# A change to a kernel

A Trainium2 kernel in Tile. Each change is traced through the code before it is run; then its result is given, and at the end why.

## The inputs

From the reference program:

~~~python
D_MODEL = 1024
BATCH = 1
SEQ = 128
DEPTH = 2
DEC_BATCH = 1
DEC_SEQ = 512
PAST_LEN = 128
GRID_W = 64
N_BRANCH = 4
BRANCH_W = D_MODEL // 2
SSM_GROUP = 16
SSM_GROUPS = BRANCH_W // SSM_GROUP
SSM_STATE = 64
FFT_GROUPS = 4
FFT_GW = BRANCH_W // FFT_GROUPS
MLA_HEADS = 8
NOPE_DIM = 64
ROPE_DIM = 32
V_DIM = BRANCH_W // MLA_HEADS
QK_DIM = NOPE_DIM + ROPE_DIM
Q_RANK = 3 * D_MODEL // 8
KV_RANK = D_MODEL // 4
ROPE_THETA = 10000.0
CONV_W = 3
D_FF = -(-8 * D_MODEL // (3 * 256)) * 256
Q_BLOCK = 128
EPS = 1e-6
OFF_SSM = 0
OFF_FFT = OFF_SSM + BRANCH_W
OFF_CQ = OFF_FFT + BRANCH_W
OFF_CKV = OFF_CQ + Q_RANK
OFF_KPE = OFF_CKV + KV_RANK
OFF_CONV = OFF_KPE + ROPE_DIM
IN_COLS = OFF_CONV + 3 * BRANCH_W
kernel_name = 'hybrid_diffusion_trunk_step'
~~~

The reference program's inputs, by name, type and shape:

~~~text
x_prompt: float32 [1, 128, 1024]
x_sample: float32 [1, 512, 1024]
cache_ckv: float32 [1, 2, 128, 256]
cache_kpe: float32 [1, 2, 128, 32]
state_ssm: float32 [1, 2, 2, 32, 64, 2]
c: float32 [1, 1024]
c_ctx: float32 [1024]
norm_mix_g: float32 [2, 1024]
norm_ffn_g: float32 [2, 1024]
w_ada: float32 [2, 1024, 6144]
b_ada: float32 [2, 6144]
w_in: float32 [2, 1024, 3232]
q_a_norm_g: float32 [2, 384]
kv_a_norm_g: float32 [2, 256]
w_uq: float32 [2, 384, 768]
w_ukv: float32 [2, 256, 1024]
q_norm_g: float32 [2, 96]
k_norm_g: float32 [2, 96]
ssm_lam_re: float32 [2, 2, 32, 64]
ssm_lam_im: float32 [2, 2, 32, 64]
ssm_log_dt: float32 [2, 2, 32]
ssm_b_re: float32 [2, 2, 32, 64, 16]
ssm_b_im: float32 [2, 2, 32, 64, 16]
ssm_c_re: float32 [2, 2, 32, 16, 64]
ssm_c_im: float32 [2, 2, 32, 16, 64]
ssm_d: float32 [2, 512]
w_glu: float32 [2, 512, 512]
conv_w: float32 [2, 3, 512]
w_branch: float32 [2, 4, 512, 1024]
w_gate: float32 [2, 1024, 4096]
b_gate: float32 [2, 4096]
w_out: float32 [2, 1024, 1024]
w_ffn_in: float32 [2, 1024, 5632]
w_ffn_out: float32 [2, 2816, 1024]
~~~

## The kernel

This version passes the check below. Parts that the changes do not touch are left out, as marked.

~~~python
import math
from contextlib import ExitStack
import numpy as np
import concourse.bass as bass
import concourse.tile as tile
from concourse import mybir
F32 = mybir.dt.float32
F32R = mybir.dt.float32r
AF = mybir.ActivationFunctionType
ALU = mybir.AluOpType
AX = mybir.AxisListType
PSUM = bass.MemoryType.PSUM
DRAM = bass.MemoryType.DRAM
L = 2
D = 1024
KD = 8
LAT = 512
CTX = 128
NT = LAT + CTX
HALF = NT // 2
NF = 22
NH = 8
EPS = 1e-6
TWO_PI = 2.0 * math.pi
ROUND = 12582912.0
FFN_ROUNDS = [(0, 8), (8, 16), (16, 22)]
V_GMIX, V_GFFN, V_BADA, V_BGATE, V_QA, V_KVA, V_GQ, V_GK, V_CONV, V_DSK, NV = (
    0, 8, 16, 64, 96, 99, 101, 102, 103, 115, 123)
def _tokens():
    lat = np.array([k * 8 + s for s in range(8) for k in range(64)])
    ctx = np.array([k * 8 + s for s in range(8) for k in range(16)])
    return lat, ctx
def _rope_cols():
    r = np.concatenate([np.arange(0, 32, 2), np.arange(1, 32, 2)])
    rs = np.concatenate([np.arange(1, 32, 2), np.arange(0, 32, 2)])
    return r, rs
def _constants():
    lat, ctx = _tokens()
# ... lines 39 to 41 left out
    inv = 10000.0 ** (-np.arange(8) / 8.0)
    ang = np.concatenate([(pos // 64)[:, None] * inv, (pos % 64)[:, None] * inv], -1)
    cos, sin = np.ones((NT, 16)), np.zeros((NT, 16))
    cos[:LAT], sin[:LAT] = np.cos(ang)[lat], np.sin(ang)[lat]
# ... lines 46 to 72 left out
    c["id16"] = i16
    return {k: np.ascontiguousarray(v, np.float32) for k, v in c.items()}
def _tiles(w):
    kt, n = w.shape[0] // 128, w.shape[1] // 128
    return w.reshape(kt, 128, n, 128).transpose(2, 1, 0, 3)
def _cols(v):
    return v.reshape(-1, 128).T
def pack(I):
    lat, ctx = _tokens()
# ... lines 82 to 88 left out
    wi = I["w_in"]
    conv = [1696 + a * 512 + i * 128 + np.arange(128) for i in range(4) for a in (0, 2, 1)]
    cols = np.concatenate([np.arange(1408, 1664), np.arange(1024, 1408), np.arange(0, 1024)] + conv)
    o["win"] = np.stack([_tiles(wi[l][:, cols]) for l in range(L)])
    pe = np.concatenate([1664 + r, 1664 + rs])
    o["wkpe"] = wi[:, :, pe].reshape(L, KD, 128, 64).transpose(0, 2, 1, 3)
    hq = np.concatenate([h * 96 + np.concatenate([np.arange(64), 64 + r, 64 + rs]) for h in range(NH)])
    o["wuq"] = np.stack([_tiles(I["w_uq"][l][:, hq]).reshape(4, 2, 128, 3, 128).transpose(0, 2, 1, 3, 4)
                         for l in range(L)])
    hk = np.concatenate([h * 128 + np.arange(64) for h in range(NH)])
    kv = I["w_ukv"].reshape(L, 2, 128, 1024)
    o["wuk"] = kv[..., hk].transpose(0, 2, 1, 3)
# ... lines 101 to 130 left out
    o["kpec"] = np.concatenate([I["cache_kpe"][0][..., r], I["cache_kpe"][0][..., rs]], -1)
    dp = lambda a: a.transpose(0, 1, 3, 2).reshape(L, 128, 32)
    ldt = np.broadcast_to(I["ssm_log_dt"][:, :, None, :], (L, 2, 64, 32)).reshape(L, 128, 32)
    o["lam"] = np.stack([dp(I["ssm_lam_re"]), dp(I["ssm_lam_im"]), ldt], 2)
    bt = lambda a: a.transpose(0, 1, 3, 2, 4).reshape(L, 128, 32, 16)
    o["sb"] = np.stack([bt(I["ssm_b_re"]), bt(I["ssm_b_im"])], 2)
    ct = lambda a: a.transpose(0, 1, 4, 2, 3).reshape(L, 128, 32, 16)
    o["sc"] = np.stack([ct(I["ssm_c_re"]), ct(I["ssm_c_im"])], 2)
    o["h0"] = I["state_ssm"][0].transpose(0, 1, 3, 4, 2).reshape(L, 128, 2, 32)
    return {k: np.ascontiguousarray(v, np.float32) for k, v in o.items()}
OUTS = {"yT": (128, KD, NT), "ockv": (L, 128, 2, CTX), "okpe": (L, 32, CTX), "ossm": (L, 128, 32, 2)}
def unpack(R):
# ... lines 143 to 152 left out
    kpe[0][:, ctx] = t
    ssm = R["ossm"].reshape(L, 2, 64, 32, 2).transpose(0, 1, 3, 2, 4)[None]
    return yp, ys, ckv, kpe, np.ascontiguousarray(ssm)
class Program:
    def __init__(self, tc, A, O, taps=None):
        self.tc, self.nc, self.A, self.O, self.taps = tc, tc.nc, A, O, taps or {}
        self.n = 0
    def nm(self, s):
        self.n += 1
        return f"{s}_{self.n}"
    def tap(self, name, ap):
        if name in self.taps:
            self.nc.gpsimd.dma_start(out=self.taps[name], in_=ap)
    def t(self, pool, shape, tag, dt=F32, bufs=None):
        kw = {} if bufs is None else {"bufs": bufs}
        return pool.tile(shape, dt, name=self.nm(tag), tag=tag, **kw)
    def split(self, hi, lo, src):
        self.nc.scalar.copy(out=hi, in_=src)
        self.nc.vector.tensor_sub(out=lo, in0=src, in1=hi.bitcast(F32))
    def weights(self, dram, n):
        nc = self.nc
        with self.tc.high_priority():
            raw = self.t(self.wp, [128, 1024], "wraw", bufs=3)
            nc.sync.dma_start(out=raw[:, :n], in_=dram)
            hi = self.t(self.wp, [128, 1024], "whi", F32R, bufs=3)
            lo = self.t(self.wp, [128, 1024], "wlo", F32R, bufs=3)
            self.split(hi[:, :n], lo[:, :n], raw[:, :n])
        return hi, lo
    def main_ps(self):
        return self.t(self.ps, [128, 2, 512], "main", bufs=2)
    def side_ps(self):
        return self.t(self.ps, [128, 2, 512], "side", bufs=2)
    def gemm(self, ps, w, w0, wstep, m, xs, kts):
        nc = self.nc
        hi, lo = w
        for i, k in enumerate(kts):
            a = w0 + i * wstep
            xh, xl = xs[k]
            for t, (ww, xx) in enumerate(((hi, xh), (hi, xl), (lo, xh))):
                for h in range(2):
                    nc.tensor.matmul(ps[:m, h, :HALF], ww[:, a:a + m], xx[:, h * HALF:(h + 1) * HALF],
                                     start=(i == 0 and t == 0), stop=(i == len(kts) - 1 and t == 2))
    def chunk(self, dram, kt, xs, m=128):
        w = self.weights(dram.rearrange("p k m -> p (k m)"), kt * m)
        ps = self.main_ps()
        self.gemm(ps, w, 0, m, m, xs, range(kt))
        return ps
    def mean_rstd(self, pool, sqs, count, tag):
        nc = self.nc
# ... lines 202 to 218 left out
        nc.vector.reciprocal(out=r, in_=s2.rearrange("p a b -> p (a b)"))
        return r
    def norm(self, pool, x, A, B):
        nc = self.nc
        sqs = []
        for k in range(KD):
            sq = self.t(pool, [128, NT], "nsq", bufs=4)
            nc.scalar.activation(out=sq, in_=x[k], func=AF.Square)
            sqs.append(sq)
        r = self.mean_rstd(pool, sqs, D, "nt")
        xs = []
        for k in range(KD):
            t = self.t(pool, [128, NT], "nt")
            nc.vector.tensor_mul(out=t, in0=x[k], in1=r)
            f = self.t(pool, [128, NT], "nt")
            for s, (a, b) in enumerate(((0, LAT), (LAT, NT))):
                nc.scalar.activation(out=f[:, a:b], in_=t[:, a:b], func=AF.Identity,
                                     scale=A[:, k, s:s + 1], bias=B[:, k, s:s + 1])
            xh = self.t(self.xp, [128, NT], "xh", F32R)
            xl = self.t(self.xp, [128, NT], "xl", F32R)
            self.split(xh, xl, f)
            xs.append((xh, xl))
        return xs
    def setup(self, ctx):
        nc, tc, A = self.nc, self.tc, self.A
        pool = lambda name, **k: ctx.enter_context(tc.tile_pool(name=name, **k))
        self.cp = pool("const", bufs=1)
        self.xp = pool("xn", bufs=KD)
        self.wp = pool("w", bufs=3)
        self.ps = pool("ps", bufs=2, space=PSUM)
        self.dp = pool("dram", bufs=1, space=DRAM)
        cp = self.cp
        def const(name, shape):
            t = cp.tile(shape, F32, name=name)
            nc.scalar.dma_start(out=t, in_=A[name])
            return t
        self.cond = const("cond", [128, KD, 2])
        self.vec = []
        for l in range(L):
            v = cp.tile([128, NV], F32, name=f"vec{l}")
            nc.scalar.dma_start(out=v, in_=A["vec"][l])
            self.vec.append(v)
        self.selt = const("selt", [128, 2])
        self.ident = const("ident", [128, 128])
        self.tq = const("tq", [128, NT])
        self.tk = const("tk", [128, 6, 64])
        self.cs = const("cs", [128, 256])
        self.selq = const("selq", [128, 2, 32])
        self.id16 = const("id16", [128, 16])
        self.ones = cp.tile([128, 32], F32, name="ones")
        nc.vector.memset(self.ones, 1.0)
        self.c32 = cp.tile([128, 128], F32, name="c32")
        nc.vector.memset(self.c32, 1.0 / 32.0)
        self.eps = cp.tile([128, 1], F32, name="eps")
        nc.vector.memset(self.eps, EPS)
        self.halfpi = cp.tile([128, 1], F32, name="halfpi")
        nc.vector.memset(self.halfpi, math.pi / 2)
        self.scond = cp.tile([128, KD, 32], F32, name="scond")
        nc.gpsimd.memset(self.scond, 0.0)
        nc.scalar.activation(out=self.scond[:, :, 0:2], in_=self.cond, func=AF.Silu)
        self.ada = [cp.tile([128, 48, 2], F32, name=f"ada{l}") for l in range(L)]
        self.mod = [cp.tile([128, 2, KD, 2], F32, name=f"mod{l}") for l in range(L)]
        d = lambda name, shape: self.dp.tile(shape, F32, name=name)
        self.d_et = [d(f"d_et{l}", [8, 128, 2, 4, 128]) for l in range(L)]
        self.d_f = [d(f"d_f{l}", [8, 128, 2, 4, 128]) for l in range(L)]
        self.d_k = [d(f"d_k{l}", [32, 16, 240]) for l in range(L)]
        self.d_r = [d(f"d_r{l}", [4, 128, 2, 8, 81]) for l in range(L)]
        self.d_mag = [d(f"d_mag{l}", [128, 32]) for l in range(L)]
        self.d_u = [d(f"d_u{l}", [32, 8, 16, 80]) for l in range(L)]
        self.d_y = [d(f"d_y{l}", [4, 128, 8, 80]) for l in range(L)]
        self.d_br = [[d(f"d_br{l}{k}", [4, 128, NT]) for k in range(3)] for l in range(L)]
        self.d_x = d("d_x", [KD, 128, NT])
    def modulation(self, pool, l, f0, f1):
        nc = self.nc
        pt = self.side_ps()
        for n in range(f0 // 2, f1 // 2):
            pm = self.main_ps()
            for g in range(2):
                with self.tc.high_priority():
                    raw = self.t(self.wp, [128, 1024], "wraw", bufs=3)
                    nc.sync.dma_start(out=raw, in_=self.A["wada"][l, n, g].rearrange("p k m -> p (k m)"))
                for j in range(4):
                    nc.tensor.matmul(pm[32 * j:32 * j + 32, 0, :256], self.scond[:, 4 * g + j, :],
                                     raw[:, 256 * j:256 * j + 256], start=(g == 0), stop=(g == 1),
                                     tile_position=(0, 32 * j))
            s = self.t(pool, [128, 256], "adas", bufs=1)
            nc.scalar.copy(out=s, in_=pm[:, 0, :256])
            for i in range(2):
                f = 2 * n + i - f0
                nc.tensor.matmul(pt[:, 0, 2 * f:2 * f + 2], s[:, 128 * i:128 * i + 128], self.selt,
                                 start=True, stop=True)
        m = f1 - f0
        nc.vector.tensor_add(out=self.ada[l][:, f0:f1, :],
                             in0=pt[:, 0, :2 * m].rearrange("p (f s) -> p f s", s=2),
                             in1=self.vec[l][:, V_BADA + f0:V_BADA + f1].unsqueeze(2).to_broadcast([128, m, 2]))
    def scale_cols(self, l, which):
        nc = self.nc
        sc = self.ada[l][:, 8 + 24 * which:16 + 24 * which, :]
        v0 = (V_GMIX, V_GFFN)[which]
        out = self.mod[l][:, which]
        g = self.vec[l][:, v0:v0 + 8].unsqueeze(2).to_broadcast([128, KD, 2])
        nc.vector.tensor_scalar_add(out=out, in0=sc, scalar1=1.0)
        nc.vector.tensor_mul(out=out, in0=out, in1=g)
        return out
    def latents(self, pool, l, xs):
        nc, A, v = self.nc, self.A, self.vec[l]
        def low_rank(n, c0, gcol):
            raw, sq = [], []
            for i in range(n):
                ps = self.chunk(A["win"][l, c0 + i], KD, xs)
                f = self.t(pool, [128, NT], "at")
                nc.scalar.copy(out=f.rearrange("p (a b) -> p a b", a=2), in_=ps[:, :, :HALF])
                q = self.t(pool, [128, NT], "at")
                nc.scalar.activation(out=q.rearrange("p (a b) -> p a b", a=2), in_=ps[:, :, :HALF], func=AF.Square)
                raw.append(f)
                sq.append(q)
            r = self.mean_rstd(pool, sq, 128 * n, "at")
            return raw, r
        raw, r = low_rank(2, 0, V_KVA)
        self.ckv = []
        for i in range(2):
            f = self.t(pool, [128, 768], "at")
            nc.scalar.dma_start(out=f[:, LAT:640], in_=A["ckvc"][l, :, i, :])
            for a, b, o in ((0, LAT, 0), (LAT, NT, 640)):
                nc.vector.scalar_tensor_tensor(out=f[:, o:o + b - a], in0=raw[i][:, a:b],
                                               scalar=v[:, V_KVA + i:V_KVA + i + 1], in1=r[:, a:b],
                                               op0=ALU.mult, op1=ALU.mult)
            nc.gpsimd.dma_start(out=self.O["ockv"][l, :, i, :], in_=f[:, 640:768])
            hi, lo = self.t(pool, [128, 768], "at", F32R), self.t(pool, [128, 768], "at", F32R)
            self.split(hi, lo, f)
            self.ckv.append((hi, lo))
        w = self.weights(A["wkpe"][l].rearrange("p k m -> p (k m)"), 512)
        ps = self.main_ps()
        self.gemm(ps, w, 0, 64, 64, xs, range(KD))
        kpe = self.t(pool, [128, NT], "at")
        nc.scalar.copy(out=kpe[:64].rearrange("p (a b) -> p a b", a=2), in_=ps[:64, :, :HALF])
        nc.gpsimd.dma_start(out=self.O["okpe"][l], in_=kpe[:32, LAT:NT])
        pt = self.side_ps()
        for i in range(5):
            nc.tensor.transpose(pt[:, 0, 64 * i:64 * i + 64], kpe[:64, 128 * i:128 * i + 128], self.ident[:64, :64])
        kp = self.t(pool, [128, 6, 64], "kp", bufs=1)
        nc.scalar.dma_start(out=kp[:, 4, :], in_=A["kpec"][l])
        nc.scalar.copy(out=kp[:, 0:4, :], in_=pt[:, 0, 0:256].rearrange("p (a b) -> p a b", b=64))
        nc.scalar.copy(out=kp[:, 5, :], in_=pt[:, 0, 256:320])
        sq = self.t(pool, [128, 6, 32], "kpsq", bufs=1)
        nc.scalar.activation(out=sq, in_=kp[:, :, 0:32], func=AF.Square)
        self.sspe = self.t(pool, [128, 6], "sspe", bufs=1)
        nc.vector.tensor_reduce(out=self.sspe, in_=sq, op=ALU.add, axis=AX.X)
        tkg = self.t(pool, [128, 6, 64], "tkg", bufs=1)
        gk = self.t(pool, [128, 64], "gk", bufs=1)
        nc.scalar.dma_start(out=gk, in_=A["gkr"][l].partition_broadcast(128))
        nc.vector.tensor_mul(out=tkg, in0=self.tk, in1=gk.unsqueeze(1).to_broadcast([128, 6, 64]))
        nc.vector.tensor_mul(out=tkg, in0=tkg, in1=kp)
        self.krot = self.t(pool, [128, 6, 32], "krot", bufs=1)
        nc.vector.tensor_add(out=self.krot, in0=tkg[:, :, 0:32], in1=tkg[:, :, 32:64])
        raw, r = low_rank(3, 2, V_QA)
        self.cq = []
        for i in range(3):
            f = self.t(pool, [128, NT], "at")
            nc.vector.scalar_tensor_tensor(out=f, in0=raw[i], scalar=v[:, V_QA + i:V_QA + i + 1], in1=r,
                                           op0=ALU.mult, op1=ALU.mult)
            hi, lo = self.t(pool, [128, NT], "at", F32R), self.t(pool, [128, NT], "at", F32R)
            self.split(hi, lo, f)
            self.cq.append((hi, lo))
    def keys_values(self, pool, l):
        nc, A = self.nc, self.A
        wk = self.weights(A["wuk"][l].rearrange("p k m -> p (k m)"), 1024)
        wv = self.weights(A["wuv"][l].rearrange("p k m -> p (k m)"), 1024)
        self.kn = self.t(pool, [128, 6, 512], "kn", bufs=1)
        self.v = self.t(pool, [128, 6, 512], "v", bufs=1)
        ss = self.t(pool, [128, 6, 8], "ssk", bufs=1)
        for i in range(6):
            ps = self.main_ps()
            for b, (hi, lo) in enumerate((wk, wv)):
                for k in range(2):
                    ch, cl = (c[:, 128 * i:128 * i + 128] for c in self.ckv[k])
                    for t, (c, w) in enumerate(((ch, hi), (ch, lo), (cl, hi))):
                        nc.tensor.matmul(ps[:, b, :], c, w[:, 512 * k:512 * k + 512],
                                         start=(k == 0 and t == 0), stop=(k == 1 and t == 2))
            sq = self.t(pool, [128, NH, 64], "at")
            nc.scalar.activation(out=sq.rearrange("p a b -> p (a b)"), in_=ps[:, 0, :], func=AF.Square)
            nc.vector.tensor_reduce(out=ss[:, i, :], in_=sq, op=ALU.add, axis=AX.X)
            nc.vector.tensor_copy(out=self.kn[:, i, :], in_=ps[:, 0, :])
            nc.scalar.copy(out=self.v[:, i, :], in_=ps[:, 1, :])
        nc.vector.tensor_add(out=ss, in0=ss, in1=self.sspe.unsqueeze(2).to_broadcast([128, 6, 8]))
        nc.scalar.activation(out=ss, in_=ss, func=AF.Sqrt, scale=1.0 / 96.0, bias=self.eps)
        self.rk = self.t(pool, [128, 6, 8], "rk", bufs=1)
        nc.vector.reciprocal(out=self.rk, in_=ss)
    def queries(self, pool, l):
        nc, A, v = self.nc, self.A, self.vec[l]
        self.q = self.t(pool, [128, NH, NT], "q", bufs=1)
        st = self.side_ps()
        for c in range(4):
            w = self.weights(A["wuq"][l, c].rearrange("p a k m -> p (a k m)"), 768)
            for e in range(2):
                h = 2 * c + e
                ps = self.main_ps()
                self.gemm(ps, w, 384 * e, 128, 128, self.cq, range(3))
                sq = self.t(pool, [128, NT], "at")
                nc.scalar.activation(out=sq.rearrange("p (a b) -> p a b", a=2), in_=ps[:, :, :HALF], func=AF.Square)
                nc.vector.scalar_tensor_tensor(out=self.q[:, h, :].rearrange("p (a b) -> p a b", a=2),
                                               in0=ps[:, :, :HALF], scalar=v[:, V_GQ:V_GQ + 1],
                                               in1=self.tq.rearrange("p (a b) -> p a b", a=2),
                                               op0=ALU.mult, op1=ALU.mult)
                j = h % 4
                for b in range(2):
                    nc.tensor.matmul(st[32 * j:32 * j + 32, b, :HALF], self.selq[:, h // 4, :],
                                     sq[:, b * HALF:(b + 1) * HALF], start=(h < 4), stop=(h >= 4),
                                     tile_position=(0, 32 * j))
        s = self.t(pool, [128, NT], "at")
        nc.scalar.activation(out=s.rearrange("p (a b) -> p a b", a=2), in_=st[:, :, :HALF], func=AF.Sqrt,
                             scale=1.0 / 96.0, bias=self.eps)
        r = self.t(pool, [128, NT], "at")
        nc.vector.reciprocal(out=r, in_=s)
        pt = self.side_ps()
        flat = pt.rearrange("p a b -> p (a b)")
        for i in range(5):
            nc.tensor.transpose(flat[:, 128 * i:128 * i + 128], r[:, 128 * i:128 * i + 128], self.ident)
        self.rq = self.t(pool, [128, 5, 128], "rq", bufs=1)
        nc.scalar.activation(out=self.rq.rearrange("p a b -> p (a b)"), in_=flat[:, :640], func=AF.Copy,
                             scale=96.0 ** -0.5)
    def head(self, pool, l, h, y):
        nc, v = self.nc, self.vec[l]
        kx = self.t(pool, [128, 6, 128], "at")
        rk = self.rk[:, :, h]
        nc.vector.tensor_mul(out=kx[:, :, 0:64], in0=self.kn[:, :, 64 * h:64 * h + 64],
                             in1=rk.unsqueeze(2).to_broadcast([128, 6, 64]))
        nc.vector.tensor_mul(out=kx[:, :, 64:128].rearrange("p a (b c) -> p a b c", b=2),
                             in0=self.krot.unsqueeze(2).to_broadcast([128, 6, 2, 32]),
                             in1=rk.unsqueeze(2).unsqueeze(3).to_broadcast([128, 6, 2, 32]))
        pt = self.side_ps()
        for i in range(6):
            nc.tensor.transpose(pt[:, i // 3, 128 * (i % 3):128 * (i % 3) + 128], kx[:, i, :], self.ident)
        kh, kl = self.t(pool, [128, 768], "at", F32R), self.t(pool, [128, 768], "at", F32R)
        gk = v[:, V_GK:V_GK + 1]
        nc.scalar.activation(out=kh.rearrange("p (a b) -> p a b", a=2), in_=pt[:, :, :384], func=AF.Copy, scale=gk)
        nc.vector.scalar_tensor_tensor(out=kl.rearrange("p (a b) -> p a b", a=2), in0=pt[:, :, :384], scalar=gk,
                                       in1=kh.bitcast(F32).rearrange("p (a b) -> p a b", a=2),
                                       op0=ALU.mult, op1=ALU.subtract)
        qh, ql = self.t(pool, [128, NT], "at", F32R), self.t(pool, [128, NT], "at", F32R)
        self.split(qh, ql, self.q[:, h, :])
        e = 64 * (h % 2)
        for i in range(5):
            nk = 640 if i < 4 else 128
            k0 = 0 if i < 4 else 640
            rq = self.rq[:, i, 32 * (h % 4) + h // 4:32 * (h % 4) + h // 4 + 1]
            ps = self.side_ps()
            qs = slice(128 * i, 128 * i + 128)
            step = min(nk, HALF)
            for t, (a, b) in enumerate(((qh, kh), (qh, kl), (ql, kh))):
                for c in range(nk // step):
                    nc.tensor.matmul(ps[:, c, :step], a[:, qs], b[:, k0 + c * step:k0 + (c + 1) * step],
                                     start=(t == 0), stop=(t == 2))
            s = ps[:, :nk // step, :step]
            small = self.t(pool, [128, 4], "sm", bufs=4)
            nc.vector.tensor_reduce(out=small[:, 0:1], in_=s, op=ALU.max, axis=AX.XY, negate=True)
            nc.vector.tensor_mul(out=small[:, 1:2], in0=small[:, 0:1], in1=rq)
            p = self.t(pool, [128, 640], "at")
            nc.scalar.activation(out=p[:, :nk].rearrange("p (a b) -> p a b", b=step), in_=s, func=AF.Exp,
                                 scale=rq, bias=small[:, 1:2], accum_out=small[:, 2:3])
            nc.vector.reciprocal(out=small[:, 3:4], in_=small[:, 2:3])
            nc.vector.tensor_scalar_mul(out=p[:, :nk], in0=p[:, :nk], scalar1=small[:, 3:4])
            pt = self.side_ps()
            flat = pt.rearrange("p a b -> p (a b)")
            n = nk // 128
            for c in range(n):
                nc.tensor.transpose(flat[:, 128 * c:128 * c + 128], p[:, 128 * c:128 * c + 128], self.ident)
            pT = self.t(pool, [128, 640], "at")
            nc.scalar.copy(out=pT[:, :nk], in_=flat[:, :nk])
            out = pt[e:e + 64, 1, 256:384]
            for c in range(n):
                kt = c if i < 4 else 5
                nc.tensor.matmul(out, self.v[:, kt, 64 * h:64 * h + 64], pT[:, 128 * c:128 * c + 128],
                                 start=(c == 0), stop=(c == n - 1), tile_position=(0, e))
            nc.vector.tensor_copy(out=y[e:e + 64, qs], in_=out)
    def fourier(self, pool, l, i, ps, dft, dftc):
        nc = self.nc
        u = self.t(pool, [128, NT], "ct")
        nc.scalar.copy(out=u.rearrange("p (a b) -> p a b", a=2), in_=ps[:, :, :HALF])
        pq = self.t(pool, [128, 5, 256], "pq", bufs=1)
        p1, p2 = self.side_ps(), None
        for t in range(4):
            nc.tensor.matmul(p1[:, t // 2, 256 * (t % 2):256 * (t % 2) + 256], u[:, 128 * t:128 * t + 128], self.cs,
                             start=True, stop=True)
        nc.scalar.copy(out=pq[:, 0:4, :], in_=p1.rearrange("p a (b c) -> p (a b) c", b=2))
        p2 = self.side_ps()
        nc.tensor.matmul(p2[:, 0, :256], u[:, LAT:NT], self.cs, start=True, stop=True)
        nc.scalar.copy(out=pq[:, 4, :], in_=p2[:, 0, :256])
        p3 = self.side_ps()
        for a in range(2):
            for t in range(4):
                nc.tensor.matmul(p3[:, a, :HALF], pq[:, t, 128 * a:128 * a + 128], dft[:, a, t, :],
                                 start=(t == 0), stop=(t == 3))
        for a in range(2):
            nc.tensor.matmul(p3[:, 0, 384:512], pq[:, 4, 128 * a:128 * a + 128], dftc[:, a, :],
                             start=(a == 0), stop=(a == 1))
        b = self.t(pool, [128, HALF], "ct")
        nc.scalar.copy(out=b, in_=p3[:, 1, :HALF])
        y = self.t(pool, [128, NT], "ct")
        nc.vector.tensor_sub(out=y[:, 0:HALF], in0=p3[:, 0, :HALF], in1=b)
        nc.vector.tensor_add(out=y[:, HALF:LAT], in0=p3[:, 0, 255:63:-1], in1=b[:, 255:63:-1])
        nc.vector.tensor_copy(out=y[:, LAT:NT], in_=p3[:, 0, 384:512])
        nc.gpsimd.dma_start(out=self.d_br[l][1][i], in_=y)
    def conv(self, pool, l, i, xs):
        nc = self.nc
        w = [self.vec[l][:, V_CONV + 3 * i + t:V_CONV + 3 * i + t + 1] for t in range(3)]
        two = lambda ap: ap.rearrange("p (a b) -> p a b", a=2)
        ps = self.chunk(self.A["win"][l, 13 + 3 * i], KD, xs)
        h = self.t(pool, [128, NT], "ct")
        nc.scalar.copy(out=two(h), in_=ps[:, :, :HALF])
        ps = self.chunk(self.A["win"][l, 14 + 3 * i], KD, xs)
        t = self.t(pool, [128, NT], "ct")
        nc.vector.tensor_mul(out=two(t), in0=ps[:, :, :HALF], in1=two(h))
        y = self.t(pool, [128, NT], "ct")
        nc.vector.tensor_scalar_mul(out=y, in0=t, scalar1=w[1])
        for o, n in ((0, 64), (LAT, 16)):
            e = o + 8 * n
            for wt, dst, src in ((w[0], (o + n, e), (o, e - n)), (w[0], (o + 1, o + n), (e - n, e - 1)),
                                 (w[2], (o, e - n), (o + n, e)), (w[2], (e - n, e - 1), (o + 1, o + n))):
                nc.vector.scalar_tensor_tensor(out=y[:, dst[0]:dst[1]], in0=t[:, src[0]:src[1]], scalar=wt,
                                               in1=y[:, dst[0]:dst[1]], op0=ALU.mult, op1=ALU.add)
        ps = self.chunk(self.A["win"][l, 15 + 3 * i], KD, xs)
        nc.vector.tensor_mul(out=two(y), in0=ps[:, :, :HALF], in1=two(y))
        nc.gpsimd.dma_start(out=self.d_br[l][2][i], in_=y)
    def ssm_tables(self, pool, l):
        nc, A = self.nc, self.A
        T = lambda shape, tag, **k: self.t(pool, shape, tag, **k)
        sm = lambda tag, n=1: T([128, n, 32] if n > 1 else [128, 32], tag, bufs=1)
        V = nc.vector
        lam = sm("t_lam", 3)
# ... lines 549 to 578 left out
        def cmul(o, a, b, shape, tmp, neg_im=False):
            t1, t2 = tmp
            V.tensor_mul(out=t1, in0=a[0], in1=b[0])
            V.tensor_mul(out=t2, in0=a[1], in1=b[1])
            V.tensor_sub(out=o[0], in0=t1, in1=t2)
            V.tensor_mul(out=t1, in0=a[0], in1=b[1])
            V.tensor_mul(out=t2, in0=a[1], in1=b[0])
            V.tensor_add(out=o[1], in0=t1, in1=t2)
        for w in (1, 2, 4):
            tmp = [T([128, 4, 32], "t_tmp4", bufs=2)[:, :w, :] for _ in range(2)]
            cmul([pw[:, c, w + 1:2 * w + 1, :] for c in range(2)], [pw[:, c, 1:w + 1, :] for c in range(2)],
                 [pw[:, c, w, :].unsqueeze(1).to_broadcast([128, w, 32]) for c in range(2)], None, tmp)
        pc = T([128, 2, 10, 32], "t_pc", bufs=1)
        pb = T([128, 2, 8, 32], "t_pb", bufs=1)
        for c in range(2):
            nc.scalar.copy(out=pc[0:64, c, 0:9, :], in_=pw[0:64, c, :, :])
            V.memset(pc[0:64, c, 9, :], 0.0)
            nc.scalar.copy(out=pc[64:128, c, 1:10, :], in_=pw[64:128, c, 8::-1, :])
            V.memset(pc[64:128, c, 0, :], 0.0)
            nc.scalar.copy(out=pb[0:64, c, :, :], in_=pw[0:64, c, 7::-1, :])
            nc.scalar.copy(out=pb[64:128, c, :, :], in_=pw[64:128, c, 0:8, :])
        den, t1, t2 = sm("t_den"), sm("t_s1"), sm("t_s2")
        V.tensor_mul(out=t1, in0=lre, in1=lre)
# ... lines 602 to 616 left out
        for blk in range(8):
# ... lines 618 to 625 left out
            tmp = [T([128, 4, 10, 16], "t_tmp", bufs=2) for _ in range(2)]
            cmul([bb[:, 0, 0:4, :], bb[:, 1, 0:4, :]], f, [b[:, 0], b[:, 1]], None, [t[:, :, 0, :] for t in tmp])
            G = T([128, 2, 4, 10, 16], "t_G", bufs=1)
            sh = [128, 4, 10, 16]
# ... lines 630 to 641 left out
            for i in range(2):
                nc.gpsimd.dma_start(out=self.d_f[l][blk, :, i].rearrange("p g (j c) -> p g j c", c=16),
                                    in_=G[:, i, :, 1:9, :])
            pk = self.side_ps()
            for i in range(2):
                for j in range(4):
                    for d in range(2):
                        rows = slice(64 * d, 64 * d + 64)
                        nc.tensor.matmul(
                            pk[32 * j:32 * j + 32, d, :128],
                            bb[rows, i, j:j + 2, :].rearrange("p a b -> p (a b)"),
                            G[rows, i, j, 2 * d:2 * d + 8, :].rearrange("p a b -> p (a b)"),
                            start=(i == 0), stop=(i == 1), tile_position=(64 * d, 32 * j))
            kx = T([128, 240], "t_kx", bufs=2)
            nc.scalar.copy(out=kx[:, 0:128], in_=pk[:, 1, 0:128])
            nc.scalar.copy(out=kx[:, 128:240], in_=pk[:, 0, 16:128])
            V.tensor_add(out=kx[:, 112:128], in0=kx[:, 112:128], in1=pk[:, 0, 0:16])
            V.scalar_tensor_tensor(out=kx[:, 112:128], in0=self.id16,
                                   scalar=self.vec[l][:, V_DSK + blk:V_DSK + blk + 1],
# ... lines 661 to 663 left out
            E = T([128, 2, 4, 8, 16], "t_E", bufs=1)
            sh = [128, 4, 8, 16]
            tmp = [T([128, 4, 10, 16], "t_tmp", bufs=2)[:, :, 0:8, :] for _ in range(2)]
            cmul([E[:, 0], E[:, 1]], [bb[:, i, 0:4, :].unsqueeze(2).to_broadcast(sh) for i in range(2)],
                 [pb[:, i, :, g0:g0 + 4].rearrange("p j g -> p g j").unsqueeze(3).to_broadcast(sh) for i in range(2)],
                 None, tmp)
            pe = self.side_ps()
            for i in range(2):
# ... lines 672 to 677 left out
        for blk in range(4):
            R = T([128, 2, 8, 81], "t_G", bufs=1)
# ... lines 680 to 683 left out
            for w in (1, 2, 4, 8, 16, 32):
# ... lines 685 to 687 left out
                cmul([R[:, i, :, w + 1:w + 1 + m] for i in range(2)], [R[:, i, :, 1:1 + m] for i in range(2)],
                     [R[:, i, :, w:w + 1].to_broadcast([128, 8, m]) for i in range(2)], None, tmp)
            nc.scalar.copy(out=R[:, :, :, 64:81], in_=R[:, :, :, 0:17])
            nc.gpsimd.dma_start(out=self.d_r[l][blk], in_=R)
    def ssm_block(self, pool, l, b, ycm):
        nc, V = self.nc, self.nc.vector
        T = lambda shape, tag, bufs: self.t(pool, shape, tag, bufs=bufs)
        S = lambda: self.t(pool, [128, 8, 81], "s_t", bufs=6)
# ... lines 696 to 700 left out
        R = T([128, 2, 8, 81], "s_R", 1)
# ... lines 702 to 706 left out
        F = T([128, 2, 2, 4, 128], "s_F", 1)
        nc.sync.dma_start(out=F.rearrange("p b i g m -> p b (i g m)"),
                          in_=self.d_f[l][2 * b:2 * b + 2].rearrange("b p i g m -> p b (i g m)"))
        M = T([128, 8, 128], "s_M", 1)
# ... lines 711 to 736 left out
        Rr, Ri = R[:, 0], R[:, 1]
        t1, t2, dr, di = S(), S(), S(), None
        V.tensor_mul(out=t1, in0=Rr, in1=sri[0])
        V.tensor_mul(out=t2, in0=Ri, in1=sri[1])
# ... lines 741 to 745 left out
        V.tensor_sub(out=di, in0=t1, in1=t2)
        flat = lambda x: x.rearrange("p g k -> p (g k)")
        w = []
        for x in (dr, di):
# ... lines 750 to 752 left out
        X = []
# ... lines 754 to 777 left out
    def glu(self, pool, l, ycm):
# ... lines 779 to 785 left out
        for c in range(2):
            w = self.weights(self.A["wglu"][l, c].rearrange("p a k m -> p (a k m)"), 1024)
            for e in range(2):
# ... lines 789 to 801 left out
                out.append((hi, lo))
        return out
    def branch(self, pool, l, k, ys, acc, xs, first):
        nc = self.nc
        if ys is None:
            ys = []
            for i in range(4):
# ... lines 809 to 812 left out
                ys.append((hi, lo))
        w = None
        for d in range(KD):
            n = k * KD + d
            pg = self.chunk(self.A["wgate"][l, n], KD, xs)
            s = self.t(pool, [128, NT], "m_s")
            two = lambda ap: ap.rearrange("p (a b) -> p a b", a=2)
            nc.scalar.activation(out=two(s), in_=pg[:, :, :HALF], func=AF.Sigmoid,
                                 bias=self.vec[l][:, V_BGATE + n:V_BGATE + n + 1])
            if d % 2 == 0:
                w = self.weights(self.A["wbr"][l, k, d // 2].rearrange("p a k m -> p (a k m)"), 1024)
            pp = self.main_ps()
            self.gemm(pp, w, 512 * (d % 2), 128, 128, ys, range(4))
            if first:
                nc.vector.tensor_mul(out=two(acc[d]), in0=pp[:, :, :HALF], in1=two(s))
            else:
                nc.vector.tensor_mul(out=two(s), in0=pp[:, :, :HALF], in1=two(s))
                nc.vector.tensor_add(out=acc[d], in0=acc[d], in1=s)
    def residual(self, x, ps, gcol):
        nc = self.nc
        for o, p, n, s in ((0, ps[:, 0, 0:HALF], HALF, 0), (HALF, ps[:, 1, 0:LAT - HALF], LAT - HALF, 0),
                           (LAT, ps[:, 1, LAT - HALF:HALF], CTX, 1)):
            nc.vector.scalar_tensor_tensor(out=x[:, o:o + n], in0=p, scalar=gcol[:, s:s + 1], in1=x[:, o:o + n],
                                           op0=ALU.mult, op1=ALU.add)
    def mixer_in(self, l, xs):
        nc, tc = self.nc, self.tc
        with tc.tile_pool(name=f"p1a{l}", bufs=12, reuse_waits="tile") as pa, \
                tc.tile_pool(name=f"p1b{l}", bufs=6, reuse_waits="tile") as pb:
            two = lambda ap: ap.rearrange("p (a b) -> p a b", a=2)
            self.latents(pa, l, xs)
            for i in range(4):
                ps = self.chunk(self.A["win"][l, 5 + i], KD, xs)
                u = self.t(pb, [128, 8, 80], "ct")
                h0, h1 = ps[:, 0, :HALF], ps[:, 1, :HALF]
                nc.scalar.copy(out=u[:, 0:5, 0:64], in_=h0.rearrange("p (s k) -> p s k", k=64))
                nc.scalar.copy(out=u[:, 5:8, 0:64], in_=h1[:, 0:192].rearrange("p (s k) -> p s k", k=64))
                nc.scalar.copy(out=u[:, :, 64:80], in_=h1[:, 192:320].rearrange("p (s k) -> p s k", k=16))
                for g in range(8):
                    nc.gpsimd.dma_start(out=self.d_u[l][8 * i + g].rearrange("s c k -> c s k"),
                                        in_=u[16 * g:16 * g + 16])
            self.keys_values(pa, l)
            self.queries(pa, l)
            y = None
            for h in range(NH):
                if h % 2 == 0:
                    y = self.t(pa, [128, NT], "ya", bufs=1)
                self.head(pa, l, h, y)
                if h % 2:
                    nc.gpsimd.dma_start(out=self.d_br[l][0][h // 2], in_=y)
            dft = self.t(pb, [128, 2, 4, HALF], "dft", bufs=1)
            nc.scalar.dma_start(out=dft, in_=self.A["dft"])
            dftc = self.t(pb, [128, 2, 128], "dftc", bufs=1)
            nc.scalar.dma_start(out=dftc, in_=self.A["dftc"])
            for i in range(4):
                ps = self.chunk(self.A["win"][l, 9 + i], KD, xs)
                self.fourier(pb, l, i, ps, dft, dftc)
            for i in range(4):
                self.conv(pb, l, i, xs)
    def mixer_out(self, l, xs):
        tc = self.tc
        with tc.tile_pool(name=f"p2{l}", bufs=2, reuse_waits="tile") as p:
            acc = [self.t(p, [128, NT], "acc", bufs=KD) for _ in range(KD)]
            ycm = [self.t(p, [128, 8, 80], "ycm", bufs=4) for _ in range(4)]
            self.ybufs = 12
            for b in range(4):
                self.ssm_block(p, l, b, ycm[b])
            orig = self.t
            def t(pool, shape, tag, dt=F32, bufs=None):
                return orig(pool, shape, tag, dt, 12 if tag == "yb" else bufs)
            self.t = t
            self.branch(p, l, 3, None, acc, xs, True)
            self.branch(p, l, 1, None, acc, xs, False)
            self.branch(p, l, 2, None, acc, xs, False)
            ys = self.glu(p, l, ycm)
            self.branch(p, l, 0, ys, acc, xs, False)
            self.t = orig
            out = []
            for d in range(KD):
                self.tap(f"mg{l}_{d}", acc[d])
                xh = self.t(self.xp, [128, NT], "xh", F32R)
                xl = self.t(self.xp, [128, NT], "xl", F32R)
                self.split(xh, xl, acc[d])
                out.append((xh, xl))
        return out
    def tail(self, l, ms):
        nc, tc, A = self.nc, self.tc, self.A
        last = l == L - 1
        with tc.tile_pool(name=f"p3{l}", bufs=3, reuse_waits="tile") as p:
            x = []
            for d in range(KD):
                t = self.t(p, [128, NT], "x", bufs=KD)
                nc.gpsimd.dma_start(out=t, in_=A["xT"][:, d, :] if l == 0 else self.d_x[d])
                x.append(t)
            for d in range(KD):
                ps = self.chunk(A["wout"][l, d], KD, ms)
                self.residual(x[d], ps, self.ada[l][:, 16 + d, :])
                self.tap(f"xm{l}_{d}", x[d])
            xs = self.norm(p, x, self.scale_cols(l, 1), self.ada[l][:, 24:32, :])
            two = lambda ap: ap.rearrange("p (a b) -> p a b", a=2)
            hs = [None] * NF
            def ffn_in(f):
                pg = self.chunk(A["wfi"][l, f], KD, xs)
                s = self.t(p, [128, NT], "f_s", bufs=2)
                nc.scalar.activation(out=two(s), in_=pg[:, :, :HALF], func=AF.Silu)
                pu = self.chunk(A["wfi"][l, NF + f], KD, xs)
                nc.vector.tensor_mul(out=two(s), in0=pu[:, :, :HALF], in1=two(s))
                hi = self.t(p, [128, NT], "hh", F32R, bufs=9)
                lo = self.t(p, [128, NT], "hl", F32R, bufs=9)
                self.split(hi, lo, s)
                hs[f] = (hi, lo)
            nxt = 0
            for r, (f0, f1) in enumerate(FFN_ROUNDS):
                while nxt < min(f1 + 1, NF):
                    ffn_in(nxt)
                    nxt += 1
                for d in range(KD):
                    ps = self.chunk(A["wfo"][l, d][:, f0:f1, :], f1 - f0, hs[f0:f1])
                    self.residual(x[d], ps, self.ada[l][:, 40 + d, :])
                    if r == len(FFN_ROUNDS) - 1:
                        nc.gpsimd.dma_start(out=self.O["yT"][:, d, :] if last else self.d_x[d], in_=x[d])
            if last:
                return None
            with tc.tile_pool(name=f"p3t{l}", bufs=2, reuse_waits="tile") as pt:
                self.modulation(pt, l + 1, 0, 48)
                self.ssm_tables(pt, l + 1)
                return self.norm(p, x, self.scale_cols(l + 1, 0), self.ada[l + 1][:, 0:8, :])
    def emit(self):
        with ExitStack() as ctx:
            self.setup(ctx)
            nc, tc = self.nc, self.tc
            with tc.tile_pool(name="p0t", bufs=2, reuse_waits="tile") as pt, \
                    tc.tile_pool(name="p0", bufs=3, reuse_waits="tile") as p:
                x = []
                for d in range(KD):
                    t = self.t(p, [128, NT], "x", bufs=KD)
                    nc.scalar.dma_start(out=t, in_=self.A["xT"][:, d, :])
                    x.append(t)
                self.modulation(pt, 0, 0, 16)
                xs = self.norm(p, x, self.scale_cols(0, 0), self.ada[0][:, 0:8, :])
                self.ssm_tables(pt, 0)
                self.modulation(pt, 0, 16, 48)
            for l in range(L):
                if l == 0:
                    for k in range(KD):
                        self.tap(f"xh{l}_{k}", xs[k][0].bitcast(F32))
                self.mixer_in(l, xs)
                ms = self.mixer_out(l, xs)
                xs = self.tail(l, ms)
def kernel(**inputs):
    import concourse.bacc as _bacc
    from concourse.bass_utils import run_bass_kernel_spmd as _run
    arrays = pack({k: np.asarray(v) for k, v in inputs.items()})
    nc = _bacc.Bacc("TRN2", target_bir_lowering=False, num_devices=1)
    A = {n: nc.dram_tensor(n, a.shape, mybir.dt.from_np(a.dtype), kind="ExternalInput").ap()
         for n, a in arrays.items()}
    O = {n: nc.dram_tensor(n, s, F32, kind="ExternalOutput").ap() for n, s in OUTS.items()}
    with tile.TileContext(nc) as tc:
        Program(tc, A, O).emit()
    r = _run(nc, [arrays], core_ids=[0])
    return unpack({n: r.results[0][n] for n in OUTS})
~~~

## The check

Each version is built for the chip and then run in the instruction-level simulator with its race detector on. The run must end, and the outputs must be finite and agree with the reference within bounds. A version can fail by a data race, a semaphore race, a deadlock, NaN or inf, wrong values, a read of memory that it has not written, or a refusal by the build. The simulator fills memory that was never written with NaN and refuses most reads of bytes that still belong to an earlier tile. Tile gives a tile its slot at its first write; tiles of one tag take their slots in the order in which the code first writes them, while other ready work may be reordered; a deadlock over slots is found when the kernel is built. The race detector takes semaphore waits and drains, with what follows from them, as order. Queue order serves between TensorE's matmuls and transposes, except in the row-tile case below; on another engine it does not order a compute instruction's write after an earlier compute instruction's read, whatever the distance. It also counts as data races, when nothing orders them, two engines on one PSUM bank and 32-partition quadrant, reads included; two matmuls from different row tiles of one tiling mode into one bank and quadrant; and two Pool instructions in which different Q7 cores both read or both write the same 16 partitions, the cores being counted from each operand's start partition. A wait on an engine's compute instruction covers its earlier compute instructions. Most reads of SBUF or PSUM bytes last written under another tensor's name are refused, padding included.

## Change 1, to the kernel above

~~~diff
--- before.py
+++ after.py
@@ -301,7 +301,7 @@
                     nc.tensor.matmul(pm[32 * j:32 * j + 32, 0, :256], self.scond[:, 4 * g + j, :],
                                      raw[:, 256 * j:256 * j + 256], start=(g == 0), stop=(g == 1),
                                      tile_position=(0, 32 * j))
-            s = self.t(pool, [128, 256], "adas", bufs=1)
+            s = self.t(self.cp, [128, 256], "adas", bufs=1)
             nc.scalar.copy(out=s, in_=pm[:, 0, :256])
             for i in range(2):
                 f = 2 * n + i - f0
@@ -380,12 +380,12 @@
             hi, lo = self.t(pool, [128, NT], "at", F32R), self.t(pool, [128, NT], "at", F32R)
             self.split(hi, lo, f)
             self.cq.append((hi, lo))
-    def keys_values(self, pool, l):
+    def keys_values(self, pk, pool, l):
         nc, A = self.nc, self.A
         wk = self.weights(A["wuk"][l].rearrange("p k m -> p (k m)"), 1024)
         wv = self.weights(A["wuv"][l].rearrange("p k m -> p (k m)"), 1024)
-        self.kn = self.t(pool, [128, 6, 512], "kn", bufs=1)
-        self.v = self.t(pool, [128, 6, 512], "v", bufs=1)
+        self.kn = self.t(pk, [128, 6, 512], "kn", bufs=1)
+        self.v = self.t(pk, [128, 6, 512], "v", bufs=1)
         ss = self.t(pool, [128, 6, 8], "ssk", bufs=1)
         for i in range(6):
             ps = self.main_ps()
@@ -402,11 +402,11 @@
             nc.scalar.copy(out=self.v[:, i, :], in_=ps[:, 1, :])
         nc.vector.tensor_add(out=ss, in0=ss, in1=self.sspe.unsqueeze(2).to_broadcast([128, 6, 8]))
         nc.scalar.activation(out=ss, in_=ss, func=AF.Sqrt, scale=1.0 / 96.0, bias=self.eps)
-        self.rk = self.t(pool, [128, 6, 8], "rk", bufs=1)
+        self.rk = self.t(pk, [128, 6, 8], "rk", bufs=1)
         nc.vector.reciprocal(out=self.rk, in_=ss)
-    def queries(self, pool, l):
+    def queries(self, pk, pool, l):
         nc, A, v = self.nc, self.A, self.vec[l]
-        self.q = self.t(pool, [128, NH, NT], "q", bufs=1)
+        self.q = self.t(pk, [128, NH, NT], "q", bufs=1)
         st = self.side_ps()
         for c in range(4):
             w = self.weights(A["wuq"][l, c].rearrange("p a k m -> p (a k m)"), 768)
@@ -434,7 +434,7 @@
         flat = pt.rearrange("p a b -> p (a b)")
         for i in range(5):
             nc.tensor.transpose(flat[:, 128 * i:128 * i + 128], r[:, 128 * i:128 * i + 128], self.ident)
-        self.rq = self.t(pool, [128, 5, 128], "rq", bufs=1)
+        self.rq = self.t(pk, [128, 5, 128], "rq", bufs=1)
         nc.scalar.activation(out=self.rq.rearrange("p a b -> p (a b)"), in_=flat[:, :640], func=AF.Copy,
                              scale=96.0 ** -0.5)
     def head(self, pool, l, h, y):
@@ -836,9 +836,9 @@
                                            op0=ALU.mult, op1=ALU.add)
     def mixer_in(self, l, xs):
         nc, tc = self.nc, self.tc
-        with tc.tile_pool(name=f"p1a{l}", bufs=12, reuse_waits="tile") as pa, \
+        with tc.tile_pool(name=f"p1k{l}", bufs=1, reuse_waits="tile") as pk, \
+                tc.tile_pool(name=f"p1a{l}", bufs=12, reuse_waits="tile") as pa, \
                 tc.tile_pool(name=f"p1b{l}", bufs=6, reuse_waits="tile") as pb:
-            two = lambda ap: ap.rearrange("p (a b) -> p a b", a=2)
             self.latents(pa, l, xs)
             for i in range(4):
                 ps = self.chunk(self.A["win"][l, 5 + i], KD, xs)
@@ -850,15 +850,19 @@
                 for g in range(8):
                     nc.gpsimd.dma_start(out=self.d_u[l][8 * i + g].rearrange("s c k -> c s k"),
                                         in_=u[16 * g:16 * g + 16])
-            self.keys_values(pa, l)
-            self.queries(pa, l)
+            self.keys_values(pk, pa, l)
+            self.queries(pk, pa, l)
             y = None
             for h in range(NH):
                 if h % 2 == 0:
-                    y = self.t(pa, [128, NT], "ya", bufs=1)
+                    y = self.t(pa, [128, NT], "at")
                 self.head(pa, l, h, y)
                 if h % 2:
                     nc.gpsimd.dma_start(out=self.d_br[l][0][h // 2], in_=y)
+            for i in range(4):
+                self.conv(pb, l, i, xs)
+                if l == 0:
+                    self.modulation(None, 0, 16 + 8 * i, 24 + 8 * i)
             dft = self.t(pb, [128, 2, 4, HALF], "dft", bufs=1)
             nc.scalar.dma_start(out=dft, in_=self.A["dft"])
             dftc = self.t(pb, [128, 2, 128], "dftc", bufs=1)
@@ -866,8 +870,6 @@
             for i in range(4):
                 ps = self.chunk(self.A["win"][l, 9 + i], KD, xs)
                 self.fourier(pb, l, i, ps, dft, dftc)
-            for i in range(4):
-                self.conv(pb, l, i, xs)
     def mixer_out(self, l, xs):
         tc = self.tc
         with tc.tile_pool(name=f"p2{l}", bufs=2, reuse_waits="tile") as p:
@@ -908,6 +910,9 @@
                 self.residual(x[d], ps, self.ada[l][:, 16 + d, :])
                 self.tap(f"xm{l}_{d}", x[d])
             xs = self.norm(p, x, self.scale_cols(l, 1), self.ada[l][:, 24:32, :])
+            if not last:
+                with tc.tile_pool(name=f"p3t{l}", bufs=2, reuse_waits="tile") as pt:
+                    self.ssm_tables(pt, l + 1)
             two = lambda ap: ap.rearrange("p (a b) -> p a b", a=2)
             hs = [None] * NF
             def ffn_in(f):
@@ -924,6 +929,8 @@
             for r, (f0, f1) in enumerate(FFN_ROUNDS):
                 while nxt < min(f1 + 1, NF):
                     ffn_in(nxt)
+                    if not last and nxt % 3 == 0:
+                        self.modulation(None, l + 1, 6 * (nxt // 3), 6 * (nxt // 3) + 6)
                     nxt += 1
                 for d in range(KD):
                     ps = self.chunk(A["wfo"][l, d][:, f0:f1, :], f1 - f0, hs[f0:f1])
@@ -932,10 +939,7 @@
                         nc.gpsimd.dma_start(out=self.O["yT"][:, d, :] if last else self.d_x[d], in_=x[d])
             if last:
                 return None
-            with tc.tile_pool(name=f"p3t{l}", bufs=2, reuse_waits="tile") as pt:
-                self.modulation(pt, l + 1, 0, 48)
-                self.ssm_tables(pt, l + 1)
-                return self.norm(p, x, self.scale_cols(l + 1, 0), self.ada[l + 1][:, 0:8, :])
+            return self.norm(p, x, self.scale_cols(l + 1, 0), self.ada[l + 1][:, 0:8, :])
     def emit(self):
         with ExitStack() as ctx:
             self.setup(ctx)
@@ -947,10 +951,10 @@
                     t = self.t(p, [128, NT], "x", bufs=KD)
                     nc.scalar.dma_start(out=t, in_=self.A["xT"][:, d, :])
                     x.append(t)
-                self.modulation(pt, 0, 0, 16)
+                self.modulation(None, 0, 0, 16)
                 xs = self.norm(p, x, self.scale_cols(0, 0), self.ada[0][:, 0:8, :])
-                self.ssm_tables(pt, 0)
-                self.modulation(pt, 0, 16, 48)
+                with tc.high_priority(offset=-6000):
+                    self.ssm_tables(pt, 0)
             for l in range(L):
                 if l == 0:
                     for k in range(KD):
~~~

### Trace

1. Hunks in diff order.
- `modulation`: `adas` moves from the caller's pool to `self.cp`, tag `adas`, bufs=1.
- `keys_values`, `queries`: `kn`, `v`, `rk`, `q`, `rq` move to a new pool `pk`.
- `mixer_in`: `p1k` opens before `p1a`; lambda `two` goes; `y` moves from tag `ya` (bufs=1) to `at` (bufs=12); `conv` moves ahead of `fourier`; layer 0 gets four `modulation` calls.
- `tail`: `ssm_tables(pt, l+1)` moves ahead of the FFN; modulation is spread over `ffn_in`; the final `norm` leaves the `p3t` block.
- `emit`: `ssm_tables(pt, 0)` runs under `high_priority(offset=-6000)`; columns 16 to 48 are no longer modulated there.

2. `adas`. After the change `pool` has no other use in `modulation`, so `None` is harmless. Each trip writes `s` whole with `nc.scalar.copy(out=s, in_=pm[:, 0, :256])`, and two matmuls read it. Trip n+1 takes the single slot only after those matmuls release it. `pt` needs nothing from trip n+1 before that, so no cycle arises. All four 32-row strips of `pm` are written, j = 0..3.

3. Do the modulation ranges cover `ada`? For layer 0, `emit` covers 0..15. In `mixer_in`, i=0 covers 16..23, i=1 covers 24..31, i=2 covers 32..39 and i=3 covers 40..47. With f0=40 the loop runs n=20..23 and f = 2n+i-40 gives 0..7, so `pt` uses columns 0..15, all read. `tail(0)` then reads 16..23, 24..31, `scale_cols(l,1)` 32..39 and 40..47. Every one is traced earlier.

4. For layer 1, `nxt % 3 == 0` is tested before `nxt += 1`, so it fires at 0, 3, 6, ..., 21. That makes eight calls: 0..5 first, 18..23 at nxt=9, 42..47 at nxt=21. Rounds drive nxt through 0..8, 9..16 and 17..21 (`min(f1 + 1, NF)` is 9, 17, 22), so 21 is reached. Each call has f0 even, n=3k..3k+2, m=6, 12 `pt` columns. `norm` with `ada[1][:, 0:8]` and `scale_cols` on 8..15 follow. The range is complete, and `last` keeps layer 2 from being indexed.

5. Can `y` in the `at` ring starve it? The slot comes at the first write, `tensor_copy(out=y[e:e + 64, qs], in_=out)`, after kx, kh, kl, qh, ql, p and pT of the first trip. It is held until the DMA after the odd head. About 22 further `at` tiles are first written in that time, more than 12. A strictly rotating ring would wait on `y` for ever. The printed code refutes strict rotation: the four `ckv` halves stay live while `kpe`, three raw, three squares, three `f` and six `cq` halves, 16 tiles at least, are written before `keys_values` reads them. Slots are therefore taken as they come free. Live at once in a head: kh, kl, qh, ql, y, p, pT, plus kx briefly, at most 8 of 12. Prefetching the next head's kx cannot hold back what the present head needs, since first writes keep code order. The ring drains.

6. Are all bytes of `y` written before the DMA reads it? Head h even writes rows 0..63, h odd rows 64..127; five trips of 128 columns fill 640. All writers are VectorE, so the slot's first-write wait precedes the later ones on the same engine. The 128 extra columns of the slot (sized for 768) are never read.

7. Space in the p1 phase, bytes per partition. Constants about 9,704 plus adas 1,024; `xp` 2·8·2560 = 40,960; `wp` 9·4096 = 36,864. `pk`: 12,288·2 + 192 + 20,480 + 2,560 = 47,808. `pa`: at 12·3072 = 36,864 plus about 5,144. `pb`: 15,360 + 10,240 + 1,024. The printed sum is about 204,992; the Trainium skill's SBUF page gives roughly 208 KiB usable, 212,992. Dropping `ya` saves 2,560, so this phase shrinks by 1,536 net. In `tail`, adas leaves `p3t` and enters `cp`: no net growth. In p2 growth is 1,024, and its total cannot be formed from the printed lines.

8. `p3t` now closes before `hh` and `hl` of the outer pool are first used. Does the outer pool collide with it? The earlier code already extends outer pools after inner ones are in use (`pa` tags after `pb`'s `ct`), so placement is not by first appearance alone. A slot over `p3t` bytes would carry release waits. `ssm_tables(pt, 1)` reads `vec[1]` and inputs, and writes layer-1 DRAM tiles read only in `mixer_out(1)`; its printed lines need nothing from `ada`.

9. The lowered priority of `ssm_tables(pt, 0)`. May it fall behind a consumer? `d_f[0]` and `d_r[0]` are read in `ssm_block`, and the access history makes those loads wait whatever the priority. Can it deadlock? Its `side` tiles come first in tag order, so the first side tile of `latents` waits for them; the tables need only their inputs and their own slots, nothing from `latents`. p1 tiles placed over `p0t` wait for releases that low-priority work can still produce. Delay, then, not a cycle. The `offset` argument is not defined in the printed code and is left at that.

10. PSUM. `modulation` holds one `side` tile while its `pm` tiles come from `main`; `conv` and `ffn_in` take only `main`, and two bufs rotate because each is read by ScalarE or VectorE and freed. In `pt`, several `start=True` matmuls share bank 0; the Trainium skill's PSUM page says `first_mm` clears bits rather than data, and no column accumulates. In `pm`, each j owns its own quadrant, so g=0 and g=1 accumulate safely. All are row tile 0. The `pk` matmuls with row tiles 0 and 64 go to banks d=0 and 1 as before.

11. `conv` before `fourier`: both use `ct`, with separate destinations `d_br[l][2]` and `d_br[l][1]`. `dft` is loaded before its use. `two` has no use left in `mixer_in`. In `head`, `self.kn`, `self.v`, `self.rk`, `self.rq` and `self.q` are reached by attribute while `pk` is open.

12. Weighing: no certain fault appears. The riskiest new access is the long-held `y` in the shared `at` ring, closed by free-slot reuse and at most 8 live tiles. Residual doubt lies in the low-priority tables and the unseen p2 total. A pass is forecast.

Verdict before the run: it passes the check (chance of passing: 77 in 100).

### Result

The version passed the check.

## Why change 1 passed

A near version read memory that it had not written, or went out of bounds:

~~~text
RuntimeError: Attempt to read data for sbuf tensor ada1_101 (id: 22) accessed memory that's uninitialized
~~~

From that version to this one:

~~~diff
--- before.py
+++ after.py
@@ -930,5 +930,5 @@
                 while nxt < min(f1 + 1, NF):
                     ffn_in(nxt)
-                    if not last and nxt % 3 == 1:
+                    if not last and nxt % 3 == 0:
                         self.modulation(None, l + 1, 6 * (nxt // 3), 6 * (nxt // 3) + 6)
                     nxt += 1
~~~

The easiest break was layer 1's modulation, moved from one call over 0 to 48 into pieces inside the FFN loop. In `tail(0)`, `nxt` runs 0 to 21, because `while nxt < min(f1 + 1, NF)` stops at 9, 17 and 22. With `if not last and nxt % 3 == 0:` the calls come at 0, 3, ..., 21. That is eight calls of six columns, so all 48 columns of `ada[1]` are written. The closing `norm` needs 0 to 15; `tail(1)` reads the rest.

The near version tested `== 1`. It fired at 1, 4, ..., 19, only seven calls, with `nxt // 3` from 0 to 6, so columns 42 to 47 were never written. The next firing would need `nxt` = 22, which the loop does not reach. The message names `ada1_101` as uninitialized. The reader is likely `self.residual(x[d], ps, self.ada[l][:, 40 + d, :])` in `tail(1)` at d = 2, column 42; the message names the tensor but no instruction. The count comes from the code; the rule that unwritten bytes may as a rule not be read comes from the check and the message. The older kernel was protected by `self.modulation(pt, l + 1, 0, 48)`.

On a chip. No chip run of this version is shown, and a pass in the simulator leaves that open.

The trace in hindsight. Step 4 decided it: it counted the eight calls and their ranges, exactly where the near version fell short.

Step 7 is false in "The printed sum is about 204,992": it leaves out `pq`, [128, 5, 256], 5,120 bytes, so the printed sum is 210,112, which is about 2,700 under the usable space of about 212,800. Its "no net growth" for `tail` is false for layer 1, which had no `p3t`: there the constant pool adds 1,024.

Step 5's "About 22 further `at` tiles" recounts to 23: 8 in the rest of the even head and 15 in the odd one. Its conclusion stands.

The pass settles for the build the p2 space, the `offset` argument and the low-priority tables, on which steps 7 to 9 met left-out lines.

To carry over. When one call over a whole range is split into calls fired by a loop counter, list every firing value up to the loop's real last trip and check that the pieces cover each column read later.
